# A change to a kernel

A Trainium2 kernel in Tile. Each change is traced through the code before it is run; then its result is given, and at the end why.

## The inputs

From the reference program:

~~~python
D_MODEL = 1024
BATCH = 1
SEQ = 256
DEPTH = 2
GRID_W = 64
CTX_LEN = 256
EPS = 1e-6
F32 = jnp.float32
MLA_HEADS = 8
MLA_NOPE = 64
MLA_ROPE = 32
MLA_V = 64
MLA_Q_LORA = 256
MLA_KV_LORA = 128
ROPE_NF = MLA_ROPE // 4
ROPE_BASE = 10000.0
Q_BLOCK = 128
HY_CH = 512
HY_ORDER = 2
HY_BANDS = 16
HY_EMB_DIM = 1 + 2 * HY_BANDS
HY_FILTER_WIDTH = 64
HY_SIN_FREQ = 1.0
HY_DECAY_TARGET = 1e-2
HY_FAST_DECAY = 0.3
HY_SLOW_DECAY = 1.5
HY_MIN_DECAY = math.log(HY_DECAY_TARGET) / HY_SLOW_DECAY
HY_MAX_DECAY = math.log(HY_DECAY_TARGET) / HY_FAST_DECAY
AB_IN = MLA_Q_LORA + MLA_KV_LORA + MLA_ROPE + (HY_ORDER + 1) * HY_CH
AB_OUT = MLA_HEADS * MLA_V + HY_CH
HG_EXPAND = 128
HG_HEADS = D_MODEL // HG_EXPAND
HG_WIDTH = HG_HEADS * HG_EXPAND
HG_CHUNK = 64
FFN_HIDDEN = 2816
N_EVEN = (DEPTH + 1) // 2
N_ODD = DEPTH // 2
kernel_name = 'hybrid_mla_hyena_hgrn2_prefix_dit'
~~~

The reference program's inputs, by name, type and shape:

~~~text
x: float32 [1, 256, 1024]
c: float32 [1, 1024]
ctx: float32 [1, 256, 1024]
c_ctx: float32 [1024]
mod_w: float32 [2, 1024, 6144]
mod_b: float32 [2, 6144]
norm1_g: float32 [2, 1024]
norm2_g: float32 [2, 1024]
ffn_w_up: float32 [2, 1024, 5632]
ffn_conv_w: float32 [2, 3, 5632]
ffn_conv_b: float32 [2, 5632]
ffn_w_down: float32 [2, 2816, 1024]
ab_w_in: float32 [1, 1024, 1952]
mla_q_norm_g: float32 [1, 256]
mla_w_q_b: float32 [1, 256, 768]
mla_kv_norm_g: float32 [1, 128]
mla_w_kv_b: float32 [1, 128, 1024]
hy_conv_w: float32 [1, 3, 1536]
hy_conv_b: float32 [1, 1536]
hy_w1: float32 [1, 33, 64]
hy_b1: float32 [1, 64]
hy_w2: float32 [1, 64, 64]
hy_b2: float32 [1, 64]
hy_w3: float32 [1, 64, 2048]
hy_bias: float32 [1, 2, 512]
ab_w_out: float32 [1, 1024, 1024]
hg_w_in: float32 [1, 1024, 5120]
hg_lb_logits: float32 [2, 2, 1024]
hg_norm_g: float32 [1, 128]
hg_w_out: float32 [1, 1024, 1024]
final_norm_g: float32 [1024]
~~~

## The kernel

This version passes the check below. Parts that the changes do not touch are left out, as marked.

~~~python
import math
from contextlib import ExitStack, contextmanager
import numpy as np
import concourse.bass as bass
import concourse.tile as tile
from concourse import mybir
F32 = mybir.dt.float32
F32R = mybir.dt.float32r
U8 = mybir.dt.uint8
AF = mybir.ActivationFunctionType
ALU = mybir.AluOpType
AX = mybir.AxisListType
PSUM = bass.MemoryType.PSUM
D = 1024
# ... lines 15 to 18 left out
def constants():
# ... lines 20 to 22 left out
    selb = np.zeros((128, 2, 128), np.float32)
    for j in range(4):
        for s in range(2):
            sel[32 * j + s, s] = 1.0
            selb[32 * j + s, s, :] = 1.0
    c["sel"] = sel
    c["selb"] = selb.reshape(128, 256)
    f = np.arange(128) + 0.5
    tp = np.arange(128)
    mats = []
    for par in range(2):
        ang = 2.0 * np.pi * np.outer(2 * tp + par, f) / 512.0
        mats += [np.cos(ang), np.sin(ang)]
    for par in range(2):
        ang = 2.0 * np.pi * np.outer(f, 2 * tp + par) / 512.0
# ... lines 38 to 44 left out
    c["zfeat"] = np.ascontiguousarray(z[order].T)
# ... lines 46 to 62 left out
    c["rope"] = np.concatenate([rc, rs], axis=1)
# ... lines 64 to 71 left out
class Kern:
    def __init__(self, ctx, tc, A, out):
        self.tc, self.nc, self.A, self.out = tc, tc.nc, A, out
        self.ctx = ctx
        P = lambda name, bufs, **k: ctx.enter_context(tc.tile_pool(name=name, bufs=bufs, **k))
        self.const = P("const", 1)
        self.wp = P("wp", 1)
        self.RB, self.HB = 2, 4
    def pool(self, name, side="left"):
        return self.tc.tile_pool(name=name, bufs=1, side=side, reuse_waits="tile")
    def banks(self, name, **n):
        self.nbank = n
        assert sum(n.values()) <= 8
        @contextmanager
        def cm():
            with self.tc.tile_pool(name="ps_" + name, bufs=1, space=PSUM, reuse_waits="tile") as p:
                self.ps = p
                self.nbank = n
                yield p
        return cm()
    def bank(self, tag):
        return self.ps.tile([128, 512], F32, tag=tag, bufs=self.nbank[tag], name=tag)
    def mmps(self):
        return self.bank("mm")
    def tpps(self):
        return self.bank("tp")
# ... lines 98 to 104 left out
    def split_w(self, v):
# ... lines 106 to 112 left out
        nc.vector.tensor_tensor(lv, v, hv.bitcast(F32), op=ALU.subtract)
        return hv, lv
    def mm3(self, ps, l, r, start, stop):
        mm = self.nc.tensor.matmul
        mm(ps, lhsT=l[0], rhs=r[0], start=start, stop=False)
        mm(ps, lhsT=l[0], rhs=r[1], start=False, stop=False)
        mm(ps, lhsT=l[1], rhs=r[0], start=False, stop=stop)
    def rstd(self, pool, ss, n, d, tag):
        nc = self.nc
        r = pool.tile([128, n], F32, tag=tag, bufs=2, name=tag)
        nc.gpsimd.tensor_scalar(r, ss, 1.0 / d, EPS, op0=ALU.mult, op1=ALU.add)
        nc.gpsimd.tensor_tensor(r, r, self.mhalf[:, :n], op=ALU.pow)
        return r
    def gemm_b(self, actf, kbs, tiles, W, wkb0, c0, n, evac, chunk=4):
# ... lines 127 to 141 left out
        for t in tiles:
            evac(t, acc[t])
    def setup(self):
        nc, A, const = self.nc, self.A, self.const
        ld = nc.scalar.dma_start
        self.dq = nc.sync
        ident = const.tile([128, 128], F32, name="ident")
# ... lines 149 to 158 left out
        src = {
# ... lines 160 to 169 left out
        for l in range(2):
            src[f"fcw{l}"] = A["ffn_conv_w"][l, 0:2, :].rearrange("a b -> (a b)")
            src[f"fcw{l}b"] = A["ffn_conv_w"][l, 2, :]
            src[f"fcb{l}"] = A["ffn_conv_b"][l, :]
        self.cols = {}
        col = const.tile([128, 16 + 124 + 4 * 88], F32, name="col")
        self.colt = col
        self._groups = (g, src)
        self._coff = 0
        self.mhalf = const.tile([128, 16], F32, name="mhalf")
        nc.vector.memset(self.mhalf, -0.5)
        self.cs = const.tile([128, 8, 32], F32, name="cs")
        nc.vector.memset(self.cs, 0.0)
        self.sel = const.tile([128, 2], F32, name="sel")
        ld(out=self.sel, in_=A["sel"])
        self.bt = [const.tile([128, 512], F32, name=f"bt{i}") for i in range(2)]
# ... lines 186 to 188 left out
        self.ah = const.tile([128, 8, 512], F32R, name="ah")
        self.al = const.tile([128, 8, 512], F32R, name="al")
        self.modc = const.tile([128, 2, 4, 8, 2], F32, name="modc")
        self.scal = const.tile([128, 2, 2, 8, 2], F32, name="scal")
    def load_cols(self, gi):
        nc = self.nc
        g, src = self._groups
        n = sum(k for _, k in g[gi])
        rows = self.rowp.tile([128, 128], F32, tag="rows", bufs=2, name="rows")
        o = 0
        for name, k in g[gi]:
            self.dq.dma_start(out=rows[o : o + k, :], in_=src[name].rearrange("(r n) -> r n", n=128))
            self.cols[name] = self._coff + o
            o += k
        tp = self.tpps()
        nc.tensor.transpose(tp[:, :n], rows[:n, :], self.ident[:n, :n])
        nc.vector.tensor_copy(self.colt[:, self._coff : self._coff + n], tp[:, :n])
        self._coff += n
    def cv(self, name, i, n=1):
        o = self.cols[name] + i
        return self.colt[:, o : o + n]
    def mod_chunk(self, layer, part, half, G=None, seqs=(0, 1)):
        nc, A = self.nc, self.A
        c0 = part * D + half * 512
        bt = self.bt[self.bti]
        self.bti ^= 1
# ... lines 215 to 221 stand in the diff
            raw = self.modp.tile([128, 2, 512], F32, tag="mraw", bufs=self.MB, name="mraw")
            nc.sync.dma_start(out=raw, in_=W[h * 256 : h * 256 + 256, c0 : c0 + 512].rearrange("(k p) n -> p k n", p=128))
            raws.append(raw)
        for kb in range(8):
            j = kb % 4
            nc.tensor.matmul(ps[32 * j : 32 * j + 32, :], lhsT=self.cs[:, kb, :], rhs=raws[kb // 2][:, kb % 2, :],
                             start=(kb < 4), stop=(kb >= 4), tile_position=(0, 32 * j))
        row = self.modp.tile([128, 512], F32, tag="modrow", bufs=1, name="modrow")
# ... lines 230 to 241 stand in the diff
            dst = self.modc[:, layer, pi, half * 4 : half * 4 + 4, :]
            nc.vector.tensor_copy(dst, pc[:, :8].rearrange("p (a b) -> p a b", b=2))
            if pi in (1, 3):
                gname = "norm1_g" if pi == 1 else "norm2_g"
                gc = self.cv(gname, layer * 8 + half * 4, 4).unsqueeze(2).broadcast_to((128, 4, 2))
                nc.vector.scalar_tensor_tensor(self.scal[:, layer, pi // 2, half * 4 : half * 4 + 4, :], dst, 1.0, gc,
                                               op0=ALU.add, op1=ALU.mult)
    def square(self, pool, ss, t, c):
        sq = pool.tile([128, 512], F32, tag="sq", bufs=2, name="sq")
        self.nc.scalar.activation(sq, self.x[:, t, c * 512 : c * 512 + 512], AF.Square, accum_out=ss[:, c : c + 1])
    def normed(self, pool, ss, t, inplace=False):
        nc = self.nc
        s1 = pool.tile([128, 1], F32, tag="s1", bufs=4, name="s1")
        nc.gpsimd.tensor_tensor(s1, ss[:, 0:1], ss[:, 1:2], op=ALU.add)
        r = self.rstd(pool, s1, 1, D, "rs")
        xn = self.x[:, t, :] if inplace else pool.tile([128, D], F32, tag="xn", bufs=self.XN, name="xn")
        nc.vector.tensor_scalar(xn, self.x[:, t, :], r, None, op0=ALU.mult)
        return xn
    def new_ss(self):
        ss = self.const.tile([128, 2], F32, tag="ss", bufs=8, name="ss")
        return ss
    def modulate(self, pool, xns, s, layer, which, kps=range(4)):
        nc = self.nc
        for kp in kps:
            tp = self.tpps()
            for b in range(2):
                for i in range(2):
                    k = 2 * kp + b
                    nc.tensor.transpose(tp[:, b * 256 + i * 128 : b * 256 + i * 128 + 128],
                                        xns[i][:, k * 128 : k * 128 + 128], self.ident)
            h = pool.tile([128, 2, 256], F32, tag="hm", bufs=2, name="hm")
            for b in range(2):
                k = 2 * kp + b
                nc.scalar.activation(h[:, b, :], tp[:, b * 256 : b * 256 + 256], AF.Identity,
# ... lines 276 to 280 left out
            nc.vector.tensor_tensor(lo, h, hi.bitcast(F32), op=ALU.subtract)
# ... lines 282 to 285 left out
    def resid(self, pool, G, sss=None):
        nc = self.nc
        def mk(c):
            def evac(t, ps):
                tmp = pool.tile([128, 512], F32, tag="rtmp", bufs=2, name="rtmp")
                nc.vector.tensor_tensor(tmp, ps, G[:, t // 2, c * 512 : c * 512 + 512], op=ALU.mult)
                xs = self.x[:, t, c * 512 : c * 512 + 512]
                nc.vector.tensor_tensor(xs, xs, tmp, op=ALU.add)
                if sss is not None:
                    self.square(pool, sss[t], t, c)
            return evac
# ... lines 297 to 299 left out
    def conv3(self, y, ps, nseq, w, b):
        nc = self.nc
        nc.scalar.activation(y, ps, AF.Identity, scale=w[1], bias=b)
        yv = y.rearrange("p (s t) -> p s t", s=nseq)
        pv = ps.rearrange("p (s t) -> p s t", s=nseq)
        nc.vector.scalar_tensor_tensor(yv[:, :, 1:], pv[:, :, : SEQ - 1], w[0], yv[:, :, 1:], op0=ALU.mult, op1=ALU.add)
        nc.vector.scalar_tensor_tensor(yv[:, :, : SEQ - 1], pv[:, :, 1:], w[2], yv[:, :, : SEQ - 1], op0=ALU.mult, op1=ALU.add)
    def ffn(self, pool, layer, nseq, G, fillers, sss):
        nc, A = self.nc, self.A
# ... lines 309 to 316 left out
        for p0, p1 in parts:
            for b0 in range(p0, p1, 2):
# ... lines 319 to 323 left out
                for sp in range(spl):
                    for b in (b0, b0 + 1):
                        o = (b - b0) * 128
                        for kind, r in ((0, rg), (1, rv)):
                            if sp == 0:
# ... lines 329 to 331 left out
                            c = slice(sp * w, sp * w + w)
# ... lines 333 to 335 left out
                        if sp == spl - 1:
# ... lines 337 to 346 left out
                            nc.vector.tensor_tensor(gl[:, b - p0, :], ys[1], gh[:, b - p0, :].bitcast(F32), op=ALU.subtract)
                if fillers:
                    fillers.pop(0)()
            gt = lambda kb, t: (gh[:, kb, t * 128 : t * 128 + 128], gl[:, kb, t * 128 : t * 128 + 128])
            mkres = self.resid(pool, G, sss if p1 == NHB else None)
            for c in range(2):
                self.gemm_b(gt, list(range(p1 - p0)), tiles, Wd, p0, c * 512, 512, mkres(c))
    def sin_reduced(self, pool, out, ps, bias):
        nc = self.nc
        n = ps.shape[1]
        C1, C2, C3 = 6.28125, 0.0019350051879882812, 3.019916e-07
        MAGIC = 12582912.0
        a = pool.tile([64, n], F32, tag="sa", bufs=1, name="sa")
        k = pool.tile([64, n], F32, tag="sk", bufs=1, name="sk")
        nc.vector.tensor_scalar(a, ps, bias, None, op0=ALU.add)
        nc.vector.tensor_scalar(k, a, 1.0 / (2.0 * math.pi), MAGIC, op0=ALU.mult, op1=ALU.add)
        nc.vector.tensor_scalar(k, k, -MAGIC, None, op0=ALU.add)
        for c in (C1, C2, C3):
# ... lines 365 to 371 stand in the diff
        ld(out=z, in_=A["zfeat"])
        w1 = tmp.tile([33, 64], F32, name="hw1")
        ld(out=w1, in_=A["hy_w1"][0])
        w2 = tmp.tile([64, 64], F32, name="hw2")
        ld(out=w2, in_=A["hy_w2"][0])
        b1 = tmp.tile([64, 1], F32, name="hb1")
        ld(out=b1, in_=A["hy_b1"].rearrange("a b -> b a"))
        b2 = tmp.tile([64, 1], F32, name="hb2")
        ld(out=b2, in_=A["hy_b2"].rearrange("a b -> b a"))
        w3 = tmp.tile([64, 2048], F32, name="hw3")
        nc.sync.dma_start(out=w3, in_=A["hy_w3"][0])
        win = tmp.tile([128, 2, 512], F32, name="win")
        nc.sync.dma_start(out=win.rearrange("p a b -> p (a b)"), in_=A["win"])
        self.dft = sp.tile([128, 8, 128], F32, name="dft")
        nc.sync.dma_start(out=self.dft.rearrange("p a b -> p (a b)"), in_=A["dft"])
        a1 = tmp.tile([64, 256], F32, name="a1")
        a2 = tmp.tile([64, 256], F32, name="a2")
        ps = self.tpps()
        nc.tensor.matmul(ps[:64, :256], lhsT=w1, rhs=z, start=True, stop=True)
        self.sin_reduced(tmp, a1, ps[:64, :256], b1)
# ... lines 392 to 398 stand in the diff
                hf = tmp.tile([128, 512], F32, tag="hf", bufs=2, name="hf")
                hb = tmp.tile([128, 512], F32, tag="hb", bufs=1, name="hb")
                for d, h in ((0, hf), (1, hb)):
                    pp = self.mmps()
                    nc.tensor.matmul(pp, lhsT=a2[:, par * 128 : par * 128 + 128],
                                     rhs=w3[:, (2 * o + d) * 512 : (2 * o + d + 1) * 512], start=True, stop=True)
                    nc.vector.tensor_tensor(h, pp, win[:, par, :], op=ALU.mult)
                if par == 0:
                    dd = tmp.tile([1, 512], F32, tag="dd", bufs=1, name="dd")
                    ld(out=dd, in_=A["hy_bias"][0, o : o + 1, :])
                    nc.vector.memset(hb[0:1, :], 0.0)
                    nc.vector.tensor_tensor(hf[0:1, :], hf[0:1, :], dd, op=ALU.add)
                p = tmp.tile([128, 512], F32, tag="hp", bufs=2, name="hp")
                m = tmp.tile([128, 512], F32, tag="hmn", bufs=2, name="hmn")
                nc.vector.tensor_tensor(p, hf, hb, op=ALU.add)
                nc.gpsimd.tensor_tensor(m, hf, hb, op=ALU.subtract)
                pm.append((p, m))
            for ri in range(2):
                E, O = self.mmps(), self.mmps()
                nc.tensor.matmul(E, lhsT=self.dft[:, ri, :], rhs=pm[0][ri], start=True, stop=True)
# ... lines 419 to 427 stand in the diff
            tp = self.tpps()
            for cb in range(4):
                sv = src[:, cb, s * 256 : s * 256 + 256].rearrange("p (t two) -> p two t", two=2)[:, par, :]
                nc.tensor.transpose(tp[:, cb * 128 : cb * 128 + 128], sv, self.ident)
            u = pool.tile([128, 512], F32, tag="ut", bufs=2, name="ut")
            nc.scalar.copy(u, tp)
            ut.append(u)
        AM = []
        for ri in range(2):
            E, O = self.bank("sc"), self.bank("sc")
            nc.tensor.matmul(E, lhsT=self.dft[:, ri, :], rhs=ut[0], start=True, stop=True)
            nc.tensor.matmul(O, lhsT=self.dft[:, 2 + ri, :], rhs=ut[1], start=True, stop=True)
            es = pool.tile([128, 512], F32, tag="ues", bufs=1, name="ues")
            nc.scalar.copy(es, E)
            a = pool.tile([128, 512], F32, tag=f"ua{ri}", bufs=1, name="ua")
            m = pool.tile([128, 512], F32, tag=f"um{ri}", bufs=1, name="um")
# ... lines 444 to 455 stand in the diff
            eng.tensor_tensor(t1, ar, br, op=ALU.mult)
            eng.tensor_tensor(t2, as_, bs, op=ALU.mult)
            eng.tensor_tensor(t1, t1, t2, op=ALU.subtract)
            eng.tensor_tensor(ar, ar, bs, op=ALU.mult)
            eng.tensor_tensor(as_, as_, br, op=ALU.mult)
            eng.tensor_tensor(t2, ar, as_, op=ALU.add)
# ... lines 462 to 472 stand in the diff
            for c in range(2):
                cb = 2 * cp + c
                for par in range(2):
                    for ri in range(2):
                        nc.tensor.matmul(pv[:, c, par, :], lhsT=te[ri][par][:, cb * 128 : cb * 128 + 128],
                                         rhs=self.dft[:, 4 + 2 * par + ri, :], start=(ri == 0), stop=(ri == 1))
                evac(cb, pv[:, c, :, :])
    def rope(self, pool, v):
        nc = self.nc
        sh = pool.tile([96, 256], F32, tag="rsh", bufs=1, name="rsh")[64:96, :]
        nc.vector.stream_shuffle(sh, v, [i ^ 8 for i in range(32)])
        nc.vector.tensor_tensor(sh, sh, self.rope_t[64:96, 1, :], op=ALU.mult)
        nc.vector.tensor_tensor(v, v, self.rope_t[64:96, 0, :], op=ALU.mult)
        nc.vector.tensor_tensor(v, v, sh, op=ALU.add)
    def tok(self, t):
        return slice(t * 128, t * 128 + 128)
    def mla_first(self, mp, pool, filler):
        nc, A = self.nc, self.A
# ... lines 491 to 493 left out
        def evac(t, ps):
# ... lines 495 to 499 left out
        self.gemm_b(self.act_t, list(range(8)), [0, 1, 2, 3], A["ab_w_in"][0], 0, 0, 416, evac)
# ... lines 501 to 506 left out
        self.zh = mp.tile([128, 3, 512], F32R, name="zh")
        self.zl = mp.tile([128, 3, 512], F32R, name="zl")
        for b in range(3):
            tp = self.tpps()
            for t in range(4):
                nc.tensor.transpose(tp[:, self.tok(t)], zq[t][:, b * 128 : b * 128 + 128], self.ident)
            tmp = pool.tile([128, 512], F32, tag="ztmp", bufs=1, name="ztmp")
            g = self.cv("mla_q_norm_g", b) if b < 2 else self.cv("mla_kv_norm_g", 0)
            nc.scalar.mul(tmp, tp, g)
            nc.vector.tensor_copy(self.zh[:, b, :], tmp)
            nc.vector.tensor_tensor(self.zl[:, b, :], tmp, self.zh[:, b, :].bitcast(F32), op=ALU.subtract)
        tp = self.tpps()
        for t in range(4):
            nc.tensor.transpose(tp[:96, self.tok(t)], zq[t][:, 320:416], self.ident)
        self.kt = [mp.tile([96, 512], F32, name=f"kt{i}") for i in range(3)]
        kr = self.kt[0][64:96, :]
        nc.scalar.copy(kr, tp[64:96, :])
        self.rope(pool, kr[:, 0:256])
# ... lines 525 to 528 left out
        ov = self.const.tile([128, 2, 4, 512], F32, tag="xo", bufs=1, name="ov")
# ... lines 530 to 536 left out
    def head_weights(self, pool, hp):
        nc, A = self.nc, self.A
        raw = pool.tile([128, 640], F32, tag="hraw", bufs=1, name="hraw")
        nc.sync.dma_start(out=raw[:, :384].rearrange("p (k n) -> p k n", k=2),
                          in_=A["mla_w_q_b"][0][:, hp * 192 : hp * 192 + 192].rearrange("(k p) n -> p k n", p=128))
        nc.sync.dma_start(out=raw[:, 384:], in_=A["mla_w_kv_b"][0][:, hp * 256 : hp * 256 + 256])
# ... lines 543 to 545 left out
        nc.vector.tensor_tensor(l, raw, h.bitcast(F32), op=ALU.subtract)
        self.hw = (h, l)
    def mla_head(self, pool, h):
        nc = self.nc
        if h % 2 == 0:
            self.head_weights(pool, h // 2)
        ps = self.mmps()
        qbh, qbl = [w[:, :384].rearrange("p (k n) -> p k n", k=2) for w in self.hw]
        kvh, kvl = [w[:, 384:] for w in self.hw]
        for k in range(2):
            c = slice((h % 2) * 96, (h % 2) * 96 + 96)
            self.mm3(ps[:96, :], (qbh[:, k, c], qbl[:, k, c]), (self.zh[:, k, :], self.zl[:, k, :]), k == 0, k == 1)
        q = pool.tile([96, 512], F32, tag="q", bufs=3, name="q")
        nc.scalar.mul(q, ps[:96, :], 1.0 / math.sqrt(96.0))
        self.rope(pool, q[64:96, 0:256])
        ps = self.mmps()
        c = slice((h % 2) * 128, (h % 2) * 128 + 128)
        self.mm3(ps, (kvh[:, c], kvl[:, c]), (self.zh[:, 2, :], self.zl[:, 2, :]), True, True)
        k = self.kt[h % 3]
        nc.scalar.copy(k[:64, :], ps[:64, :])
        sums = pool.tile([128, 4], F32, tag="sums", bufs=2, name="sums")
        po = None
        pts = []
        for t in range(4):
            c0, n = (0, 512) if t < 2 else (256, 256)
            sc = self.bank("sc")
            nc.tensor.matmul(sc[:, :n], lhsT=q[:, self.tok(t)], rhs=k[:, c0 : c0 + n], start=True, stop=True)
            nm = pool.tile([128, 1], F32, tag="nm", bufs=4, name="nm")
            nc.vector.tensor_reduce(nm, sc[:, :n], axis=AX.X, op=ALU.max, negate=True)
            p = pool.tile([128, 512], F32, tag="p", bufs=3, name="p")
            nc.scalar.activation(p[:, :n], sc[:, :n], AF.Exp, bias=nm, accum_out=sums[:, t : t + 1])
            tp = self.tpps()
            for j in range(n // 128):
                nc.tensor.transpose(tp[:, j * 128 : j * 128 + 128], p[:, j * 128 : j * 128 + 128], self.ident)
            pt = pool.tile([128, 512], F32, tag="pt", bufs=3, name="pt")
            nc.vector.tensor_copy(pt[:, :n], tp[:, :n])
            if po is None:
                po = self.bank("po")
            for j in range(n // 128):
                nc.tensor.matmul(po[:, t * 64 : t * 64 + 64], lhsT=pt[:, j * 128 : j * 128 + 128],
                                 rhs=self.v[:, c0 // 128 + j, h * 64 : h * 64 + 64],
                                 start=(j == 0), stop=(j == n // 128 - 1))
        ri = pool.tile([128, 4], F32, tag="ri", bufs=2, name="ri")
        nc.vector.reciprocal(ri, sums)
        nc.vector.tensor_tensor(self.o[:, :, h * 64 : h * 64 + 64], po[:, :256].rearrange("p (t c) -> p t c", t=4),
                                ri.unsqueeze(2).broadcast_to((128, 4, 64)), op=ALU.mult)
    def mla_out(self):
        nc = self.nc
        for b in range(4):
            tp = self.tpps()
            for t in range(4):
                nc.tensor.transpose(tp[:, self.tok(t)], self.o[:, t, b * 128 : b * 128 + 128], self.ident)
            nc.scalar.copy(self.ah[:, b, :], tp)
            nc.vector.tensor_tensor(self.al[:, b, :], tp, self.ah[:, b, :].bitcast(F32), op=ALU.subtract)
    def hy_proj(self, vx, c):
        nc, A = self.nc, self.A
        raw = self.load_raw(A["ab_w_in"][0], 0, 8, 416 + c * 256, 256)
        for i in range(2):
            b = 2 * c + i
            h, l = self.split_w(raw[:, :, i * 128 : i * 128 + 128])
            ps = self.mmps()
            for k in range(8):
                self.mm3(ps, (h[:, k, :], l[:, k, :]), (self.ah[:, k, :], self.al[:, k, :]), k == 0, k == 7)
            self.conv3(vx[b // 4][:, b % 4, :], ps, 2, [self.cv("hy_conv_w", tap * 12 + b) for tap in range(3)],
                       self.cv("hy_conv_b", b))
    def load_x(self):
        self.x = self.const.tile([128, 4, D], F32, tag="xo", bufs=1, name="x")
        for s, name in ((0, "x"), (1, "ctx")):
            self.nc.sync.dma_start(out=self.x[:, 2 * s : 2 * s + 2, :],
                                   in_=self.A[name][0].rearrange("(t p) d -> p t d", p=128))
    def layer0(self):
# ... lines 617 to 633 stand in the diff
                        for part in (0, 1):
                            self.mod_chunk(0, part, half)
                        if half == 0:
                            self.load_x()
                            sss = [self.new_ss() for _ in range(4)]
                            for t in range(4):
                                for c in range(2):
                                    self.square(np_, sss[t], t, c)
# ... lines 642 to 675 stand in the diff
                        nc.vector.tensor_tensor(x2, pv, x2, op=ALU.mult)
                        if cb % 2 == 1:
                            z = vx[2][:, cb - 1 : cb + 1, s * 256 : s * 256 + 256]
                            hi = self.ah[:, 3 + cb : 5 + cb, s * 256 : s * 256 + 256]
                            lo = self.al[:, 3 + cb : 5 + cb, s * 256 : s * 256 + 256]
# ... lines 681 to 692 stand in the diff
                    self.mod_chunk(0, *f, G=G)
                mk = self.resid(hp, G)
                for c in range(2):
                    self.gemm_half(0, A["ab_w_out"][0], c, mk(c))
                sss = [self.new_ss() for _ in range(4)]
# ... lines 698 to 704 stand in the diff
                self.modp, self.MB = fp, 4
                G = fp.tile([128, 2, D], F32, name="G2")
                fl = [lambda h=h: self.mod_chunk(0, 5, h, G=G) for h in range(2)]
                for part in (0, 1, 3, 4):
                    for h in range(2):
                        fl.append(lambda p=part, h=h: self.mod_chunk(1, p, h))
                self.sss = [self.new_ss() for _ in range(4)]
                self.ffn(fp, 0, 2, G, fl, self.sss)
                assert not fl
    def gemm_half(self, kb0, W, c, evac):
        raw = self.load_raw(W, kb0, 4, c * 512, 512)
        w = [self.split_w(raw[:, s : s + 2, :]) for s in (0, 2)]
        for t in range(4):
            ps = self.mmps()
            for k in range(4):
                h, l = w[k // 2]
                self.mm3(ps, self.act_t(kb0 + k, t), (h[:, k % 2, :], l[:, k % 2, :]), k == 0, k == 3)
            evac(t, ps)
# ... lines 723 to 727 left out
    def lower_bounds(self, pool):
# ... lines 729 to 732 left out
        self.lb = self.const.tile([128, 16], F32, name="lb")
        self.omlb = self.const.tile([128, 16], F32, name="omlb")
        nc.vector.tensor_tensor(m, lg[:, 0, :], lg[:, 1, :], op=ALU.max)
        for d in range(2):
            nc.vector.tensor_tensor(e[:, d, :], lg[:, d, :], m, op=ALU.subtract)
        nc.scalar.activation(e, e, AF.Exp)
        nc.vector.tensor_tensor(m, e[:, 0, :], e[:, 1, :], op=ALU.add)
# ... lines 740 to 742 left out
        nc.vector.tensor_tensor(self.lb, e[:, 0, :], e[:, 1, :], op=ALU.add)
        nc.vector.tensor_tensor(self.lb, self.lb, e[:, 0, :], op=ALU.subtract)
        nc.vector.tensor_scalar(self.omlb, self.lb, -1.0, 1.0, op0=ALU.mult, op1=ALU.add)
    def gla_proj(self, pool, hp):
        nc, A = self.nc, self.A
        W = A["hg_w_in"][0]
        pq = self.mmps()
        raw = self.load_raw(W, 0, 8, hp * 256, 256)
# ... lines 751 to 760 left out
        K = pool.tile([128, 2, 2, 512], F32, tag="gK", bufs=2, name="gK")
        for d in range(2):
            raw = self.load_raw(W, 0, 8, (1 + d) * D + hp * 256, 256)
            for i in range(2):
# ... lines 765 to 768 left out
                hd = 2 * hp + i
                lb, om = self.lb[:, d * 8 + hd : d * 8 + hd + 1], self.omlb[:, d * 8 + hd : d * 8 + hd + 1]
                fv, kv = F[:, d, i, :], K[:, d, i, :]
                nc.scalar.activation(fv, ps, AF.Sigmoid)
                nc.scalar.activation(kv, ps, AF.Sigmoid, scale=-1.0)
                nc.vector.tensor_scalar(fv, fv, om, lb, op0=ALU.mult, op1=ALU.add)
                nc.vector.tensor_scalar(kv, kv, om, None, op0=ALU.mult)
        return q, F, K
    def gla_chain(self, pool, q, F, K):
# ... lines 778 to 782 left out
        nc.gpsimd.tensor_tensor(ks, K[:, 0, :, 0:256], K[:, 1, :, 0:256], op=ALU.add)
        att = pool.tile([128, 4, 128], F32, tag="gatt", bufs=1, name="gatt")
        pd = self.bank("ga")
# ... lines 786 to 790 left out
        Kf, Qf = K[:, 0, 0, 0:1], Q[:, 0, 0, 0:1]
# ... lines 792 to 798 left out
        for lv in range(8):
            b = 1 << lv
            Tf, tstep = Ts[lv]
            if lv < 7:
                pa = self.bank("ga")
# ... lines 804 to 814 left out
            else:
                px = self.bank("ga")
                for i in range(2):
                    nc.tensor.matmul(px[:, self.tok(2 * i)], lhsT=K[:, 0, i, 0:128], rhs=Q[:, 1, i, 128:256], start=True, stop=True)
                    nc.tensor.matmul(px[:, self.tok(2 * i + 1)], lhsT=K[:, 1, i, 128:256], rhs=Q[:, 0, i, 0:128], start=True, stop=True)
                X = pool.tile([128, 4, 128], F32, tag="gX", bufs=1, name="gX")
                nc.scalar.copy(X.rearrange("p a b -> p (a b)"), px)
            if lv < 7:
                kd, ko, to = [[2 * b, 512 // b], [1, b]], 0, 0
                td = [[2, 512 // b], [0, b]]
            else:
                kd, ko, to = [[512, 2], [1, b]], 256, 2
                td = [[4, 2], [0, b]]
            for d in range(2):
                kv = self.fap(Kf, d * 1024 + ko + (0 if d == 0 else b), kd)
                tv = self.fap(Tf, d * tstep + to + (1 if d == 0 else 0), td)
# ... lines 831 to 837 left out
        return att, X, Q, K
    def gla_out(self, pool, hp, att, X, Q, K):
        nc = self.nc
        S = pool.tile([128, 4, 128], F32, tag="gS", bufs=1, name="gS")
        pS = self.bank("ga")
        for i in range(2):
            tp = self.tpps()
            for d in range(2):
                for t in range(2):
                    nc.tensor.transpose(tp[:, self.tok(2 * d + t)], K[:, d, i, 256 + t * 128 : 384 + t * 128], self.ident)
            kt = pool.tile([128, 4, 128], F32, tag="gkt", bufs=2, name="gkt")
            nc.scalar.copy(kt.rearrange("p a b -> p (a b)"), tp)
            hd = 2 * hp + i
# ... lines 851 to 855 left out
        po = self.bank("ga")
        for i in range(2):
            hd = 2 * hp + i
            vc = slice(hd * 128, hd * 128 + 128)
            for t in range(2):
                j = 2 * i + t
                o = po[:, self.tok(j)]
                mm = nc.tensor.matmul
                mm(o, lhsT=att[:, j, :], rhs=self.vi[:, t, vc], start=True, stop=False)
                mm(o, lhsT=X[:, 2 * i + 1 - t, :], rhs=self.vi[:, 1 - t, vc], start=False, stop=False)
                mm(o, lhsT=Q[:, 1, i, self.tok(t)], rhs=S[:, 2 * i, :], start=False, stop=False)
                mm(o, lhsT=Q[:, 0, i, self.tok(t)], rhs=S[:, 2 * i + 1, :], start=False, stop=True)
# ... lines 868 to 870 left out
        nc.scalar.copy(os_.rearrange("p a b -> p (a b)"), po)
        nc.gpsimd.tensor_tensor(sq, os_, os_, op=ALU.mult)
        nc.vector.tensor_reduce(ss, sq, axis=AX.X, op=ALU.add)
        r = self.rstd(pool, ss, 4, 128, "gr")
        nc.vector.tensor_tensor(os_, os_, r.unsqueeze(2).broadcast_to((128, 4, 128)), op=ALU.mult)
        tp = self.tpps()
        for j in range(4):
            nc.tensor.transpose(tp[:, self.tok(j)], os_[:, j, :], self.ident)
        nc.scalar.mul(self.oT[:, 2 * hp : 2 * hp + 2, :], tp.rearrange("p (a b) -> p a b", a=2), self.cv("hg_norm_g", 0))
    def layer1(self):
        nc, A = self.nc, self.A
        W = A["hg_w_in"][0]
        with self.banks("hg", mm=4, ga=2, tp=2):
            with self.pool("n3") as np_:
                self.norm_mod(np_, self.sss, (0, 1), 1, 0)
            with self.pool("hg") as hg:
# ... lines 887 to 891 left out
                self.vi = hg.tile([128, 4, D], F32, name="vi")
                self.oT = hg.tile([128, 8, 256], F32, name="oT")
                def values(c):
                    def evac(t, ps):
                        nc.scalar.copy(self.vi[:, t, c * 512 : c * 512 + 512], ps)
                    self.gemm_b(self.act_t, list(range(8)), [0, 1, 2, 3], W, 0, 3 * D + c * 512, 512, evac)
                def gate(c):
                    raw = self.load_raw(W, 0, 8, 4 * D + c * 256, 256)
# ... lines 900 to 909 left out
                def gated(c, sg):
                    sv = sg.rearrange("p (a b) -> p a b", a=2)
                    nc.vector.tensor_tensor(sv, sv, self.oT[:, 2 * c : 2 * c + 2, :], op=ALU.mult)
                    hi, lo = self.ah[:, 2 * c : 2 * c + 2, 256:512], self.al[:, 2 * c : 2 * c + 2, 256:512]
                    nc.scalar.copy(hi, sv)
                    nc.vector.tensor_tensor(lo, sv, hi.bitcast(F32), op=ALU.subtract)
                with self.pool("gla") as gp:
                    pr = self.gla_proj(gp, 0)
                    for hp in range(4):
                        ch = self.gla_chain(gp, *pr)
                        if hp == 0:
                            for c in range(2):
                                values(c)
                        if hp < 3:
                            pr = self.gla_proj(gp, hp + 1)
                        else:
                            sgs = [gate(c) for c in range(4)]
# ... lines 927 to 933 stand in the diff
                for h in range(2):
                    self.mod_chunk(1, 2, h, G=G, seqs=(0,))
                sss = [self.new_ss() for _ in range(2)]
                mk = self.resid(hg, G, sss)
                for c in range(2):
                    self.gemm_b(lambda kb, t: self.act_t(kb, t + 2), list(range(8)), [0, 1], A["hg_w_out"][0], 0, c * 512, 512, mk(c))
                self.norm_mod(hg, sss, (0,), 1, 1)
            with self.pool("ffn1") as fp:
                self.modp, self.MB = fp, 4
                G = fp.tile([128, 1, D], F32, name="G4")
                fg = fp.tile([128, D], F32, name="fg")
                nc.scalar.dma_start(out=fg, in_=A["final_norm_g"].partition_broadcast(128))
                fl = [lambda h=h: self.mod_chunk(1, 5, h, G=G, seqs=(0,)) for h in range(2)]
                sss = [self.new_ss() for _ in range(2)]
                self.ffn(fp, 1, 1, G, fl, sss)
                for t in range(2):
                    s1 = fp.tile([128, 1], F32, tag="s1", bufs=2, name="s1")
                    nc.gpsimd.tensor_tensor(s1, sss[t][:, 0:1], sss[t][:, 1:2], op=ALU.add)
                    r = self.rstd(fp, s1, 1, D, "rs")
                    for c in range(2):
                        xs = self.x[:, t, c * 512 : c * 512 + 512]
                        nc.vector.scalar_tensor_tensor(xs, xs, r, fg[:, c * 512 : c * 512 + 512], op0=ALU.mult, op1=ALU.mult)
# ... lines 956 to 961 stand in the diff
def build(tc, A, out):
    with ExitStack() as ctx:
        Kern(ctx, tc, A, out).run()
_INS = ["x", "c", "ctx", "c_ctx", "mod_w", "mod_b", "norm1_g", "norm2_g", "ffn_w_up", "ffn_conv_w", "ffn_conv_b",
        "ffn_w_down", "ab_w_in", "mla_q_norm_g", "mla_w_q_b", "mla_kv_norm_g", "mla_w_kv_b", "hy_conv_w", "hy_conv_b",
        "hy_w1", "hy_b1", "hy_w2", "hy_b2", "hy_w3", "hy_bias", "ab_w_out", "hg_w_in", "hg_lb_logits", "hg_norm_g",
        "hg_w_out", "final_norm_g"]
def kernel(**inputs):
    import concourse.bacc as _bacc
    from concourse.bass_utils import run_bass_kernel_spmd as _run
    nc = _bacc.Bacc("TRN2", target_bir_lowering=False, num_devices=1)
    arrays, A = {}, {}
    src = {n: np.ascontiguousarray(inputs[n]) for n in _INS}
    src.update(constants())
    for name, a in src.items():
        arrays[f"in_{name}_dram"] = a
        A[name] = nc.dram_tensor(f"in_{name}_dram", a.shape, mybir.dt.from_np(a.dtype), kind="ExternalInput").ap()
    out = nc.dram_tensor("out_0_dram", (SEQ, D), F32, kind="ExternalOutput").ap()
# ... lines 980 to 982 left out
    return r.results[0]["out_0_dram"].reshape(1, SEQ, D)
~~~

## The check

Each version is built for the chip and then run in the instruction-level simulator with its race detector on. The run must end, and the outputs must be finite and agree with the reference within bounds. A version can fail by a data race, a semaphore race, a deadlock, NaN or inf, wrong values, a read of memory that it has not written, or a refusal by the build. The simulator fills memory that was never written with NaN and refuses most reads of bytes that still belong to an earlier tile. Tile gives a tile its slot at its first write; tiles of one tag take their slots in the order in which the code first writes them, while other ready work may be reordered; a deadlock over slots is found when the kernel is built.

## Change 1, to the kernel above

~~~diff
--- before.py
+++ after.py
@@ -215,7 +215,7 @@
         bsrc = A["mod_b"][layer : layer + 1, c0 : c0 + 512]
         nc.scalar.dma_start(out=bt[0:1, :], in_=bsrc)
         nc.scalar.dma_start(out=bt[1:2, :], in_=bsrc)
-        ps = self.bank("md")
+        ps = self.bank("sc")
         W = A["mod_w"][layer]
         raws = []
         for h in range(4):
@@ -230,12 +230,12 @@
         nc.vector.tensor_tensor(row, ps, bt, op=ALU.add)
         if part in (2, 5):
             for s in seqs:
-                pg = self.bank("md")
+                pg = self.bank("sc")
                 nc.tensor.matmul(pg, lhsT=self.selb[:, s, :], rhs=row, start=True, stop=True)
                 nc.scalar.copy(G[:, s, half * 512 : half * 512 + 512], pg)
         else:
             pi = {0: 0, 1: 1, 3: 2, 4: 3}[part]
-            pc = self.bank("md")
+            pc = self.bank("sc")
             for b in range(4):
                 nc.tensor.matmul(pc[:, 2 * b : 2 * b + 2], lhsT=row[:, b * 128 : b * 128 + 128], rhs=self.sel,
                                  start=True, stop=True)
@@ -365,7 +365,7 @@
             nc.vector.scalar_tensor_tensor(a, k, -c, a, op0=ALU.mult, op1=ALU.add)
         nc.vector.tensor_scalar(a, a, 3.1415925, -3.1415925, op0=ALU.min, op1=ALU.max)
         nc.scalar.activation(out, a, AF.Sin)
-    def hyena_spec(self, sp, tmp):
+    def hyena_spec(self, sp, kps, tmp):
         nc, A = self.nc, self.A
         ld = self.dq.dma_start
         z = tmp.tile([33, 256], F32, name="zf")
@@ -392,7 +392,7 @@
         ps = self.tpps()
         nc.tensor.matmul(ps[:64, :256], lhsT=w2, rhs=a1, start=True, stop=True)
         self.sin_reduced(tmp, a2, ps[:64, :256], b2)
-        self.K = sp.tile([128, 2, 4, 512], F32, name="kspec")
+        self.K = [kps[o].tile([128, 4, 512], F32, name=f"kspec{o}") for o in range(2)]
         for o in range(2):
             pm = []
             for par in range(2):
@@ -419,9 +419,11 @@
                 nc.tensor.matmul(O, lhsT=self.dft[:, 2 + ri, :], rhs=pm[1][ri], start=True, stop=True)
                 es = tmp.tile([128, 512], F32, tag="es", bufs=1, name="es")
                 nc.scalar.copy(es, E)
-                nc.vector.tensor_tensor(self.K[:, o, ri, :], es, O, op=ALU.add)
-                nc.vector.tensor_tensor(self.K[:, o, 2 + ri, :], es, O, op=ALU.subtract)
+                nc.vector.tensor_tensor(self.K[o][:, ri, :], es, O, op=ALU.add)
+                nc.vector.tensor_tensor(self.K[o][:, 2 + ri, :], es, O, op=ALU.subtract)
     def long_conv(self, pool, src, s, o, evac):
+        self.conv_inv(self.conv_fwd(pool, src, s, o), evac)
+    def conv_fwd(self, pool, src, s, o):
         nc = self.nc
         ut = []
         for par in range(2):
@@ -444,12 +446,11 @@
             nc.vector.tensor_tensor(a, es, O, op=ALU.add)
             nc.vector.tensor_tensor(m, es, O, op=ALU.subtract)
             AM.append((a, m))
-        T = {}
         K = self.K
         SD = []
         for x in range(2):
             ar, as_ = AM[0][x], AM[1][x]
-            br, bs = K[:, o, 2 * x, :], K[:, o, 2 * x + 1, :]
+            br, bs = K[o][:, 2 * x, :], K[o][:, 2 * x + 1, :]
             eng = nc.vector if x == 0 else nc.gpsimd
             t1 = pool.tile([128, 512], F32, tag=f"t1{x}", bufs=1, name="t1")
             t2 = pool.tile([128, 512], F32, tag=f"t2{x}", bufs=1, name="t2")
@@ -462,11 +463,13 @@
             SD.append((t1, t2))
         te = []
         for ri in range(2):
-            e = pool.tile([128, 512], F32, tag=f"te{ri}", bufs=1, name="te")
-            od = pool.tile([128, 512], F32, tag=f"to{ri}", bufs=1, name="to")
+            e, od = AM[ri]
             nc.vector.tensor_tensor(e, SD[0][ri], SD[1][ri], op=ALU.add)
             nc.vector.tensor_tensor(od, SD[0][ri], SD[1][ri], op=ALU.subtract)
             te.append((e, od))
+        return te
+    def conv_inv(self, te, evac):
+        nc = self.nc
         for cp in range(2):
             ps = self.mmps()
             pv = ps.rearrange("p (c r t) -> p c r t", c=2, r=2)
@@ -617,17 +620,17 @@
         nc, A, tc = self.nc, self.A, self.tc
         with ExitStack() as lc:
             sp = lc.enter_context(self.pool("hysp"))
-            with self.banks("start", mm=4, tp=2, md=2):
-                sctx = ExitStack()
-                s2 = sctx.enter_context(self.pool("spec"))
-                with self.pool("n1") as np_, self.pool("start") as st:
+            with self.banks("start", mm=4, tp=2, sc=2):
+                rctx = ExitStack()
+                k0 = rctx.enter_context(self.pool("k0", "right"))
+                with self.pool("spec", "right") as s2, self.pool("n1", "right") as np_, self.pool("start", "right") as st:
                     self.modp, self.MB = st, 8
                     self.rowp = s2
                     self.load_cols(0)
                     nc.scalar.activation(self.cs[:, :, 0], self.cv("c", 0, 8), AF.Silu)
                     nc.scalar.activation(self.cs[:, :, 1], self.cv("c_ctx", 0, 8), AF.Silu)
                     self.dq = nc.scalar
-                    self.hyena_spec(sp, s2)
+                    self.hyena_spec(sp, (k0, sp), s2)
                     self.dq = nc.gpsimd
                     self.load_cols(1)
                     for half in range(2):
@@ -642,34 +645,47 @@
                             xns = [self.normed(np_, sss[t], t, True) for t in range(4)]
                         for s in range(2):
                             self.modulate(np_, xns[2 * s : 2 * s + 2], s, 0, 0, kps=(2 * half, 2 * half + 1))
-                sctx.close()
                 vxp = lc.enter_context(self.pool("vx"))
-                vx = [vxp.tile([128, 4, 512], F32, name=f"vx{i}") for i in range(3)]
+                vx = [None] + [vxp.tile([128, 4, 512], F32, name=f"vx{i}") for i in (1, 2)]
                 mctx = ExitStack()
-                mp = mctx.enter_context(self.pool("mla", "right"))
-                with self.pool("mla1", "right") as m1:
-                    self.rope_t = sp.tile([96, 2, 256], F32, name="rope_t")
-                    self.dq.dma_start(out=self.rope_t[64:96].rearrange("p a b -> p (a b)"), in_=A["rope"])
-                    self.rowp = m1
-                    self.mla_first(mp, m1, lambda: self.hy_proj(vx, 0))
-                    self.selb = self.const.tile([128, 2, 128], F32, name="selb")
-                    self.dq.dma_start(out=self.selb.rearrange("p a b -> p (a b)"), in_=A["selb"])
-                    for gi in range(2, 6):
-                        self.load_cols(gi)
-            with self.banks("attn", mm=3, sc=2, tp=2, po=1):
-                with self.pool("mla2") as m2:
-                    for h in range(8):
-                        if 1 <= h < 6:
-                            self.hy_proj(vx, h)
-                        self.mla_head(m2, h)
-                self.mla_out()
-                mctx.close()
-            with self.banks("conv", mm=2, sc=3, tp=2, md=1), self.pool("hyc") as hp:
+                mp = mctx.enter_context(self.pool("mla"))
+                hp = rctx.enter_context(self.pool("hyc1", "right"))
+                m1 = rctx.enter_context(self.pool("mla1", "right"))
+                vx[0] = hp.tile([128, 4, 512], F32, name="vx0")
+                self.rope_t = sp.tile([96, 2, 256], F32, name="rope_t")
+                self.dq.dma_start(out=self.rope_t[64:96].rearrange("p a b -> p (a b)"), in_=A["rope"])
+                self.rowp = m1
                 def ev1(s):
                     def f(cb, pv):
                         x1 = vx[1][:, cb, s * 256 : s * 256 + 256].rearrange("p (t two) -> p two t", two=2)
                         nc.vector.tensor_tensor(x1, pv, x1, op=ALU.mult)
                     return f
+                self.mla_first(mp, m1, lambda: [self.hy_proj(vx, c) for c in (0, 1)])
+                self.selb = self.const.tile([128, 2, 128], F32, name="selb")
+                self.dq.dma_start(out=self.selb.rearrange("p a b -> p (a b)"), in_=A["selb"])
+                for gi in range(2, 6):
+                    self.load_cols(gi)
+                te = self.conv_fwd(hp, vx[0], 0, 0)
+                self.hy_proj(vx, 2)
+                self.hy_proj(vx, 3)
+                self.conv_inv(te, ev1(0))
+                self.long_conv(hp, vx[0], 1, 0, ev1(1))
+                rctx.close()
+            g1p = lc.enter_context(self.pool("g1", "right"))
+            G = g1p.tile([128, 2, D], F32, name="G1")
+            self.modp, self.MB = g1p, 2
+            with self.banks("attn", mm=3, sc=2, tp=2, po=1):
+                fill = [(2, 0), (2, 1), (3, 0), (3, 1), (4, 0), (4, 1)]
+                with self.pool("mla2") as m2:
+                    for h in range(8):
+                        if h in self.HYH:
+                            self.hy_proj(vx, self.HYH[h])
+                        self.mla_head(m2, h)
+                        if h in self.MODH:
+                            self.mod_chunk(0, *fill.pop(0), G=G)
+                self.mla_out()
+                mctx.close()
+            with self.banks("conv", mm=3, sc=3, tp=2), self.pool("hyc") as hp:
                 def ev2(s):
                     def f(cb, pv):
                         x2 = vx[2][:, cb, s * 256 : s * 256 + 256].rearrange("p (t two) -> p two t", two=2)
@@ -681,12 +697,7 @@
                             nc.scalar.copy(hi, z)
                             nc.gpsimd.tensor_tensor(lo, z, hi.bitcast(F32), op=ALU.subtract)
                     return f
-                self.modp, self.MB = hp, 2
                 self.load_x()
-                G = hp.tile([128, 2, D], F32, name="G1")
-                fill = [(2, 0), (2, 1), (3, 0), (3, 1), (4, 0), (4, 1)]
-                for s in range(2):
-                    self.long_conv(hp, vx[0], s, 0, ev1(s))
                 for s in range(2):
                     self.long_conv(hp, vx[1], s, 1, ev2(s))
                 for f in fill:
@@ -698,7 +709,7 @@
                 mk = self.resid(hp, G, sss)
                 for c in range(2):
                     self.gemm_half(4, A["ab_w_out"][0], c, mk(c))
-        with self.banks("ffn0", mm=5, tp=2, md=1):
+        with self.banks("ffn0", mm=5, tp=2, sc=1):
             with self.pool("n2") as np_:
                 self.norm_mod(np_, sss, (0, 1), 0, 1)
             with self.pool("ffn0") as fp:
@@ -927,7 +938,7 @@
                         self.gla_out(gp, hp, *ch)
                 for c in range(4):
                     gated(c, sgs[c])
-        with self.banks("hgo", mm=5, tp=2, md=1):
+        with self.banks("hgo", mm=5, tp=2, sc=1):
             with self.pool("hgo") as hg:
                 self.modp, self.MB = hg, 4
                 G = hg.tile([128, 1, D], F32, name="G3")
@@ -956,6 +967,7 @@
                         nc.sync.dma_start(out=self.out[t * 128 : t * 128 + 128, c * 512 : c * 512 + 512], in_=xs)
     def run(self):
         self.XN = 4
+        self.HYH, self.MODH = {1: 4, 4: 5}, (0, 2, 3, 5, 6, 7)
         self.setup()
         self.layer0()
         self.layer1()
~~~

### Trace

1. The hunks in order.
- `mod_chunk`: `ps`, `pg`, `pc` move from tag `md` to `sc`.
- `hyena_spec`: takes `kps`; `self.K` becomes a list of two [128,4,512] tiles, one in pool `k0`, one in `sp`.
- `long_conv` is split into `conv_fwd` and `conv_inv`; the `te`/`to` tiles go and the sums are written into `AM`.
- `layer0`: banks start become mm=4, tp=2, sc=2; `spec`, `n1`, `start` go right; `vx[0]` moves to a right pool `hyc1`; `mla` goes left; order 0 of the convolution moves before attention; G1 and six modulation chunks move into attention; conv banks become mm=3, sc=3, tp=2.
- `ffn0`, `hgo`: `md=1` becomes `sc=1`.
- `run`: sets `HYH` and `MODH`.

2. Does every phase calling `bank("sc")` own that tag? start: 4+2+2=8. attn: 3+2+2+1=8. conv: 3+3+2=8. ffn0 and hgo: 5+2+1=8. `conv_fwd` runs in start (sc=2) and conv (sc=3); `mod_chunk` in start, attn, ffn0 and hgo. The ffn1 pool follows hgo's mod chunks and has the same bank tags as before apart from the rename. No printed call names `md` any longer.

3. Is one `sc` slot enough in `mod_chunk`? `ps` is last read by `nc.vector.tensor_tensor(row, ps, bt, op=ALU.add)`, and `pg` or `pc` is first written by a matmul that reads `row`. The first tile is therefore free before the next needs it. With s=0, 1, the second `pg` waits for `nc.scalar.copy(G[:, s, ...], pg)` of the first, which waits on nothing later. One slot closes it.

4. Is `sc=2` enough in `conv_fwd`? `E, O = self.bank("sc"), self.bank("sc")` for ri=0; E is read by `nc.scalar.copy(es, E)`, O by the two vector ops for `a` and `m`. The ri=1 pair waits for those reads, none of which depends on ri=1. In attention, heads and chunks alternate on the tag: head 0 writes four `sc` tiles, each drained by max and Exp; then `ps` and `pg` of chunk (2,0); then head 1. Every holder is drained by its own successors, so no cycle over the tag.

5. PSUM contents under the shared tag: `ps` is written by four column tiles, `ps[32 * j : 32 * j + 32, :]`, kb 0..3 with start and kb 4..7 adding. The Trainium skill's PSUM page says that `first_mm` clears bits over the bank in the quadrants written; each j is its own quadrant, so no group clears another's. All 128 partitions are written before `row` reads them. Stale scores or conv data from the slot's earlier user are overwritten by kb<4.

6. MB=2 while four `raw` tiles are made before any matmul: does this lock in attention? raw 0 and 1 load; raw 2's DMA waits for matmuls kb 0, 1; raw 3's for kb 2, 3. Those matmuls need only raw 0 and 1, `cs` and `ps`. `ps` needs an `sc` slot, freed by an earlier head's Exp and max. On the sync queue sit also `hraw` and weight loads; `hraw` (bufs=1) waits for the split of the previous pair, which depends on no later raw. The bt loads on the scalar queue wait for the `row` of two chunks earlier, which needs PE and vector work already queued. No loop forms.

7. Names and fill: `HYH = {1: 4, 4: 5}` issues `hy_proj` 4 at head 1 and 5 at head 4. Chunks 0,1 come from the filler, 2 and 3 explicitly: 0..5 once each. b=2c+i: c 0,1 give `vx[0]`, c 2,3 `vx[1]`, c 4,5 `vx[2]`. `vx[0]` is assigned before `mla_first`. `MODH` holds six heads 0,2,3,5,6,7, so six pops empty `fill`, and `for f in fill` later runs zero times. `G`, `modp`, `MB` are set before attention.

8. Order in the moved convolution: `te = self.conv_fwd(hp, vx[0], 0, 0)` reads `vx[0]` complete after chunks 0,1. `conv_inv(te, ev1(0))` multiplies into `vx[1]`, produced by `hy_proj` 2 and 3 just before. Then s=1. Order 1 of the convolution comes in the conv phase, after `vx[2]` is complete. `K[0]` and `vx[0]` are used only by order 0, so `rctx.close()` after s=1 ends no live tile.

9. Writing `te` into `AM`: is something overwritten too early? For x=0, `ar`=AM[0][0], `as_`=AM[1][0]; for x=1 AM[0][1] and AM[1][1], on GpSimd. Results live in `t1`, `t2`. Then `e`=AM[0][0] and `od`=AM[0][1] for ri=0, AM[1] for ri=1; sources are only SD tiles. The old AM values are dead once both x passes end, and the tracked write-after-read makes vector wait for GpSimd. The s=1 `ua0` tile waits for the PE reads in `conv_inv` of s=0, already earlier in the code.

10. Who wrote the operands of the moved mod chunks? `selb` is loaded before `load_cols(2..5)`, ahead of attention. `norm2_g` for part 4 comes from a column group; the group lists are left out, but all six calls precede attention. `hy_conv_w` was needed by the filler chunk already, and taps for all b share that name. `cs` and `sel` are constants.

11. `ah`/`al`: `hy_proj` 5 at head 4 still reads them; `mla_out` overwrites blocks 0..3 after all heads, tracked. `x`: slot `xo` passes to `ov`, then back in `load_x` after `mla_out`; no mod chunk reads x.

12. Pool nesting. Left: sp, vx, mla, mla2; mla2 closes, then `mctx`, then hyc opens. Right: k0, then spec/n1/start closed by the with, then hyc1, mla1, all closed by `rctx`, then g1 until `lc` ends. Both sides are last in, first out.

13. Space beyond const and wp, which are partly unseen. Start: K's 16 KiB is split between k0 and sp, total unchanged. MLA stage: sp about 14, vx 16, mla about 18, k0 8, hyc1 30, mla1 about 12, near 98 KiB. The old conv stage printed sp 22, vx 24 and hyc about 56, near 102. Attention: 14+16+18+18+32, about 98. Conv shrinks. The peak does not visibly grow, though mla1 is partly left out.

14. Operand rules: GpSimd still touches SBUF only; conv evacuations from PSUM stay on vector with one PSUM input (`pv`) beside SBUF `x1`. The filler's lambda returns a list that nothing printed uses.

15. Weighing: no fault was followed to an end. The riskiest new access is `te` living in `ua*`/`um*` across two projections; it closes on `conv_inv(te, ev1(0))` standing before the s=1 `long_conv`. Remaining doubt is space in the MLA stage and the slots of the extra filler. The forecast is that it passes.

Verdict before the run: it passes the check (chance of passing: 83 in 100).

### Result

The version passed the check.

## Why change 1 passed

A near version read memory that it had not written, or went out of bounds:

~~~text
RuntimeError: Attempt to read data for sbuf tensor vx1_492 (id: 106) accessed memory that's potentially conflicting with
  - mraw_394 (line 222, 
~~~

From that version to this one:

~~~diff
--- before.py
+++ after.py
@@ -423,4 +423,6 @@
                 nc.vector.tensor_tensor(self.K[o][:, 2 + ri, :], es, O, op=ALU.subtract)
     def long_conv(self, pool, src, s, o, evac):
+        self.conv_inv(self.conv_fwd(pool, src, s, o), evac)
+    def conv_fwd(self, pool, src, s, o):
         nc = self.nc
         ut = []
@@ -466,4 +468,7 @@
             nc.vector.tensor_tensor(od, SD[0][ri], SD[1][ri], op=ALU.subtract)
             te.append((e, od))
+        return te
+    def conv_inv(self, te, evac):
+        nc = self.nc
         for cp in range(2):
             ps = self.mmps()
@@ -661,7 +666,8 @@
                 for gi in range(2, 6):
                     self.load_cols(gi)
+                te = self.conv_fwd(hp, vx[0], 0, 0)
                 self.hy_proj(vx, 2)
-                self.long_conv(hp, vx[0], 0, 0, ev1(0))
                 self.hy_proj(vx, 3)
+                self.conv_inv(te, ev1(0))
                 self.long_conv(hp, vx[0], 1, 0, ev1(1))
                 rctx.close()
~~~

The easiest place to break is order 0 of the convolution, now run before attention. `ev1` does `nc.vector.tensor_tensor(x1, pv, x1, op=ALU.mult)`: it reads `vx[1]` in place. With b=2c+i, `vx[1]` blocks 0 and 1 come from `hy_proj` 2, blocks 2 and 3 from `hy_proj` 3. `conv_inv` evacuates cb 0 to 3, so it needs both. Here `self.hy_proj(vx, 3)` stands before `self.conv_inv(te, ev1(0))`, so all four blocks are written first.

The near version called `self.long_conv(hp, vx[0], 0, 0, ev1(0))` between the two projections. Its cp=1 trip read blocks 2 and 3 of `vx[1]` before any write. Tile draws dependencies from earlier accesses, so a later writer in the code cannot supply an earlier read. The message fits: the read of `vx1_492` met bytes that still belonged to `mraw_394`, the raw weight tile of `mod_chunk`. That the failing read is cb 2 is likely, since the message does not name the instruction. The rule comes from the code order and the message.

Splitting `conv_fwd` off keeps a forward transform ahead of the projections, since of the `vx` tiles it reads only `vx[0]`, complete after the filler's chunks 0 and 1.

On a chip. No chip run of this version is shown, and a pass in the simulator leaves that open.

The trace in hindsight. Step 8 decided it: it places `conv_inv(te, ev1(0))` after `hy_proj` 2 and 3, and step 7's b=2c+i gives the blocks. Step 15 ranked the reuse of `AM` as the riskiest access; the near run shows the riskier one was the in-place read of `vx[1]`. No printed fact in step 8 is false.

Step 13 rested on left-out tiles and on estimates; the pass settles that space sufficed. Step 10 left the column groups open and step 14 the filler's use; the pass settles both for this build. Step 2's "The ffn1 pool follows hgo's mod chunks" holds: the printed indentation puts that pool inside `self.banks("hgo", mm=5, tp=2, sc=1)`, so its modulation chunks own the tag.

To carry over. When an in-place evacuation is moved earlier among the calls that fill its target, map each block it reads to the call that writes it and check that all of those calls come first in the code.
